# A change to a kernel

A Trainium2 kernel in raw Bass. Each change is traced through the code before it is run; then its result is given, and at the end why.

## The inputs

From the reference program:

~~~python
D_MODEL = 2048
BATCH = 1
SEQ = 512
DEPTH = 2
DEC_BATCH = 8
DEC_SEQ = 8
PAST_LEN = 1024
PAGE_SIZE = 128
N_A_LAYERS = DEPTH // 2
N_B_LAYERS = DEPTH - N_A_LAYERS
D_CONV = D_MODEL
CONV_WIDTH = 3
N_HEADS = 16
Q_LORA_RANK = 512
KV_LORA_RANK = 512
QK_NOPE_DIM = 128
QK_ROPE_DIM = 64
V_HEAD_DIM = 128
D_ATTN = N_HEADS * V_HEAD_DIM
SOFTMAX_SCALE = (QK_NOPE_DIM + QK_ROPE_DIM) ** -0.5
ROPE_THETA = 10000.0
RMS_EPS = 1e-6
Q_BLOCK = 128
kernel_name = "yoco_shortconv_mla_step"
_drawn_inputs = setup_inputs
def setup_inputs(seed: int = 0) -> dict:
    key = jax.random.key(seed)
    ks = jax.random.split(key, 26)
    f32 = jnp.float32
    n_pages = PAST_LEN // PAGE_SIZE
    n_used = DEC_BATCH * n_pages
    n_pool = n_used + max(1, n_used // 4)
    nrm = lambda k, shape, s: jax.random.normal(k, shape, f32) * s
    page_table = jax.random.permutation(ks[0], n_pool)[:n_used].reshape(DEC_BATCH, n_pages).astype(jnp.int32)
    return {
        'x_prompt': nrm(ks[1], (BATCH, SEQ, D_MODEL), 1.0),
        'x_sample': nrm(ks[2], (DEC_BATCH, DEC_SEQ, D_MODEL), 1.0),
        'state_conv': nrm(ks[3], (N_A_LAYERS, DEC_BATCH, CONV_WIDTH - 1, D_CONV), 1.0),
        'cache_ckv': nrm(ks[4], (n_pool, PAGE_SIZE, KV_LORA_RANK), 1.0),
        'cache_kpe': nrm(ks[5], (n_pool, PAGE_SIZE, QK_ROPE_DIM), 1.0),
        'page_table': page_table,
        'c_prompt': nrm(ks[6], (BATCH, D_MODEL), 1.0),
        'c_sample': nrm(ks[7], (DEC_BATCH, D_MODEL), 1.0),
        'w_ada': nrm(ks[8], (DEPTH, D_MODEL, 3 * D_MODEL), 0.5 * D_MODEL ** -0.5),
        'b_ada': nrm(ks[9], (DEPTH, 3 * D_MODEL), 0.02),
        'g_pre': 1.0 + nrm(ks[10], (DEPTH, D_MODEL), 0.02),
        'g_post': 1.0 + nrm(ks[11], (DEPTH, D_MODEL), 0.02),
        'conv_w_in': nrm(ks[12], (N_A_LAYERS, D_MODEL, 4 * D_CONV), D_MODEL ** -0.5),
        'conv_w': nrm(ks[13], (N_A_LAYERS, CONV_WIDTH, D_CONV), CONV_WIDTH ** -0.5),
        'conv_w_out': nrm(ks[14], (N_A_LAYERS, D_CONV, D_MODEL), D_CONV ** -0.5),
        'kv_g_in': 1.0 + nrm(ks[15], (D_MODEL,), 0.02),
        'kv_w_down': nrm(ks[16], (D_MODEL, KV_LORA_RANK + QK_ROPE_DIM), D_MODEL ** -0.5),
        'kv_g_latent': 1.0 + nrm(ks[17], (KV_LORA_RANK,), 0.02),
        'kv_w_up': nrm(ks[18], (KV_LORA_RANK, N_HEADS, QK_NOPE_DIM + V_HEAD_DIM), KV_LORA_RANK ** -0.5),
        'mla_w_in': nrm(ks[19], (N_B_LAYERS, D_MODEL, Q_LORA_RANK + D_ATTN), D_MODEL ** -0.5),
        'mla_g_q': 1.0 + nrm(ks[20], (N_B_LAYERS, Q_LORA_RANK), 0.02),
        'mla_w_uq': nrm(ks[21], (N_B_LAYERS, Q_LORA_RANK, N_HEADS * (QK_NOPE_DIM + QK_ROPE_DIM)), Q_LORA_RANK ** -0.5),
        'mla_w_out': nrm(ks[22], (N_B_LAYERS, D_ATTN, D_MODEL), D_ATTN ** -0.5),
    }
def setup_inputs(seed=0):
    import zlib
    import numpy as np
    out = dict(_drawn_inputs(seed))
    spreads = {}
    factors = {'g_post': 7.071, 'kv_g_in': 2.749, 'kv_g_latent': 2.977, 'mla_g_q': 8.0}
    for name, (base, spread) in spreads.items():
        noise = np.random.default_rng([zlib.crc32(name.encode()), seed]).standard_normal(out[name].shape)
        drawn = base * np.exp(spread * noise) if base else spread * noise
        out[name] = __import__('jax').numpy.asarray(drawn.astype(out[name].dtype))
    for name, factor in factors.items():
        out[name] = (out[name] * factor).astype(out[name].dtype)
    return out
~~~

## The kernel

This version passes the check below. Parts that the changes do not touch are left out, as marked.

~~~python
from contextlib import ExitStack
import numpy as np
import concourse.bass as bass
from concourse import mybir
F32 = mybir.dt.float32
F32R = mybir.dt.float32r
I32 = mybir.dt.int32
ALU = mybir.AluOpType
ACT = mybir.ActivationFunctionType
AX = mybir.AxisListType
P = 128
D = 2048
KT = D // P
TP = 512
NB, NS = 8, 8
TS = NB * NS
T = TP + TS
HALF = T // 2
H = 16
# ... lines 20 to 30 left out
G = 4
QT = TP // P
# ... lines 33 to 42 stand in the diff
AT4 = 4
RG = 32
# ... lines 45 to 47 left out
W_PRE = KT // 2
# ... lines 49 to 51 left out
W_KV = W_PAIR + PROD * (PAIRS - 1)
S_KV = W_PRE + 4 * (UNITS + PAIRS)
RAW_TURNS = W_PRE // 2 + UNITS + 2 + PAIRS - 1
PART_TURNS = 16 * (W_PRE // 2)
# ... lines 56 to 61 left out
W_GRP = W_MLA + 2 * (CT + H) + H // G
W_OUT = W_GRP + 6 * (H // G)
# ... lines 64 to 80 left out
class Chunk:
    def __init__(self, c, k=0, i=None):
        self.c, self.k, self.i = c, k, i
    def __add__(self, d):
        return Chunk(self.c + d, self.k, self.i)
    def at(self, d=0):
        return self.c + d if self.i is None else self.i * self.k + (self.c + d)
    @property
    def slot(self):
        return self.c % 2
    def turns(self):
        first = self.c // 2 + 1 if self.c < W_PRE else (self.c - W_KV) // 2 + (RAW_TURNS + 1)
        return first if self.i is None else self.i * (self.k // 2) + first
    def src(self):
        return self.at() if self.c < W_PRE else self.at(S_KV - W_KV)
def build(nc, wstream, adastream, x_in, small_in, cos_in, sin_in, pages, ptab, wk_in, wv_in,
          y_out, cst_out, ckv_out, kpe_out, rope_park, y_park):
    with ExitStack() as ctx:
# ... lines 99 to 130 left out
        BH, BL = (at(f"b12_{n}", xo + i * HK * HALF, [P, HK, HALF], F32R) for i, n in enumerate(("hi", "lo")))
        WR = at("w_raw", place(2 * CH), [P, 2, CH])
        WH = at("w_hi", place(2 * CH), [P, 2, CH], F32R)
        WL = at("w_lo", place(2 * CH), [P, 2, CH], F32R)
        po = place(2 * KT * T)
        OH = at("operand_hi", po, [P, KT * T], F32R)
        OL = at("operand_lo", po + KT * T, [P, KT * T], F32R)
# ... lines 138 to 143 left out
        QLAT = at("q_lat", po + 14336, [P, CT, NB, P])
# ... lines 145 to 180 left out
        UP = at("u_prompt", uo, [P, TP + 2])
# ... lines 182 to 184 left out
        to = place(3 * T)
# ... lines 186 to 195 left out
        RA11, RA12 = WR[:, 0, :], WR[:, 1, :]
        ZS = [at(f"silu_z{a}", ro + a * HALF, [P, HALF]) for a in range(2)]
        def piece(name, k, low):
            return at(name, po + low * KT * T + k * T + HALF, [P, HALF])
        P1, P5, C12, C22 = ([piece(f"{n}_{u}", k, u == "v") for u in "vu"]
                            for k, n in enumerate(("p1", "p5", "c12", "c22")))
        C21 = [piece(f"c21_{u}", 4 + i, 1) for i, u in enumerate("vu")]
        Y = [piece(f"y{a}", 6 + a, 1) for a in range(2)]
        C11 = [piece(f"c11_{u}", 4 + i, 0) for i, u in enumerate("vu")]
        ADA_THIRD = at("ada_third", po + 4 * T, [P, 4, T])[:, :, HALF:HALF + 2 * P]
        ADA6 = [ADA_RING[:, j, :] for j in range(2)] + [ADA_FIRST[:, j, :] for j in range(4)] + [RA22, RS1]
        ring_slot = [c % 8 if c < FIRST8 else (c - FIRST8) % RING for c in range(8 * ADA0)]
        ring_turn = [ring_slot[:c + 1].count(ring_slot[c]) for c in range(8 * ADA0)]
# ... lines 209 to 216 left out
        PS = ctx.enter_context(nc.psum_tensor("ps", [P, 8, 512], F32))
# ... lines 218 to 227 left out
        def wait(eng, s, value):
            if not isinstance(value, int) or value > 0:
                eng.wait_ge(s, value)
        def summed(n, which):
            return n * 4 + (1, 3, 2, 4)[which - 1]
# ... lines 233 to 241 stand in the diff
        def pair_unit(y, q):
            n = UNITS - 1 + q + y * (PAIRS - 1)
            return n, (q + 1) % 2, n - 2 if q > 1 else UNITS - 1 + y * (PAIRS - 1)
        def pair_raw(y, q, slot):
            return 16 * (RAW_BEFORE[y][slot] + q)
# ... lines 247 to 254 left out
        raw_landed = [sem(f"raw_landed{i}") for i in range(2)]
        w_hi_ready, w_lo_ready, w_used = sem("w_hi_ready"), sem("w_lo_ready"), sem("w_used")
# ... lines 257 to 261 left out
        part_sums, part_copied, part_evac = sem("part_sums"), sem("part_copied"), sem("part_evac")
        t_raw, t_hi, t_lo, pre_copied = (sem(n) for n in ("t_raw", "t_hi", "t_lo", "pre_copied"))
# ... lines 264 to 271 left out
        u_done, z_ready, gate_done = sem("u_done"), sem("z_ready"), sem("gate_done")
# ... lines 273 to 309 left out
        def load_pages(eng, b, dst, lo, hi, landed, used, per=0):
# ... lines 311 to 317 left out
        def _(sp):
            def load_w(n, width=CH):
                if n.i is not None or n.c >= 2:
                    sp.wait_ge(w_lo_ready, n.at(-1))
                src = wstream[bass.ds(n.src(), 1), :, 0:width].rearrange("a p n -> p (a n)")
                sp.dma_start(WR[:, n.slot, 0:width], src).then_inc(raw_landed[n.slot], 16)
            def load_ada(blk, j, dst, landed):
                src = adastream[bass.ds(blk, 1), bass.ds(j, 1), :, :].rearrange("a b p n -> p (a b n)")
                sp.dma_start(dst, src).then_inc(landed, 16)
            sp.dma_start(SM[:, :], small_in).then_inc(small_landed, 16)
            for q in range(4):
                w = KT * T // 4
                sp.dma_start(X[:, q * w:(q + 1) * w], x_in[:, q * w:(q + 1) * w]).then_inc(x_landed[q], 16)
# ... lines 331 to 338 stand in the diff
                    slot = ring_slot[c]
                    if ring_turn[c] > 1:
# ... lines 341 to 347 stand in the diff
                    sp.wait_ge(ada_used, FIRST8)
                    load_part(0, 3, RS1[:, :], a21_landed)
                    load_part(0, 3, RA22[:, :], a22_landed)
            for part, dst, landed in ((0, RA11, raw_landed[0]), (1, RA12, raw_landed[1])):
                sp.wait_ge(w_lo_ready, W_PRE - 1 + part)
                load_part(0, part, dst, landed)
            def load_mod(m, j):
                sp.wait_ge(ada_used, m * 8 + (8 * ADA0 - 2 + (j if j > 2 else (1, 2, 0)[j])))
                blk = m * 2 + (2 * ADA0 + j // 4)
                src = adastream[bass.ds(blk, 1), bass.ds(j % 4, 1), :, :].rearrange("a b p n -> p (a b n)")
                dst = ADA6[j % 3][:, :]
                if j % 3 == 2:
                    if isinstance(m, int) and m == 0:
                        sp.wait_ge(w_used, W_PRE)
                    src, dst = src.rearrange("p (k n) -> p k n", k=4), ADA_THIRD
                sp.dma_start(dst, src).then_inc(ada_landed[j % 3], 16)
            def park_y(m):
# ... lines 365 to 393 stand in the diff
            for q, idx in enumerate((1, 2, 4)):
                for j in ((3, 4, 5), (), (6, 7))[q]:
                    load_mod(m, j)
                if q == 0:
                    sp.wait_ge(y_parked, 32 * m)
                if q == 2:
                    sp.wait_ge(part_sums, summed(UNITS - 1, 4))
                    load_part(UNITS, 0, WR[:, 0, :], raw_landed[0])
                sp.wait_ge(w_used, operand(m, 0, idx).at(1))
                sp.dma_start(B1[:, 4 * q * T:4 * (q + 1) * T], y_park[:, 4 * q * T:4 * (q + 1) * T]).then_inc(x_landed[q], 16)
            sp.wait_ge(w_lo_ready, operand(m, 0, 5).at(1))
# ... lines 405 to 407 left out
            sp.wait_ge(w_lo_ready, operand(m, 0, 6).at(1))
# ... lines 409 to 411 left out
            for i, (unit, part) in enumerate(((UNITS, 1), (UNITS, 3), (UNITS + 1, 0), (UNITS + 1, 1))):
                sp.wait_ge(w_lo_ready, W_PLAIN + i + 1)
# ... lines 414 to 417 left out
            sp.wait_ge(gate_done, KT)
            sp.dma_start(cst_out, CST[:, :]).then_inc(stored, 16)
            def load_pair(y, q, part, dst, landed):
                sp.dma_start(dst, wstream[S_PAIRS[y] + 4 * q + part, :, :]).then_inc(landed, 16)
# ... lines 422 to 431 left out
            def b1_back(first, end):
                c = slice(first * T, end * T)
                sp.dma_start(B1[:, c], y_park[:, c]).then_inc(x_landed[first // 4], 16)
            def pair_loads(y, q):
                n = pair_unit(y, q)[0]
                if q < PAIRS - 1:
# ... lines 438 to 441 left out
                    sp.wait_ge(w_lo_ready, pair_operand(y, q, 4).at(1))
                    load_pair(y, q + 1, 2, RA21[:, :], a21_landed)
                    sp.wait_ge(w_lo_ready, pair_operand(y, q, 5).at(1))
                    load_pair(y, q + 1, 1, RA12, raw_landed[1])
                    park_pair(y, q - 1)
                    sp.wait_ge(w_lo_ready, pair_operand(y, q, 6).at(1))
# ... lines 448 to 450 left out
            for g, idx in enumerate((1, 2)):
                sp.wait_ge(w_used, pair_operand(0, PAIRS - 1, idx).at(1))
# ... lines 453 to 513 left out
            def group_loads(g, n, last):
                for k in range(6):
                    load_w(n + k)
                if last:
                    sp.wait_ge(tables_landed, 48)
                    sp.wait_ge(w_used, W_OUT)
# ... lines 520 to 545 left out
            load_pair(1, 1, 2, RA21[:, :], a21_landed)
            load_pair(1, 1, 3, RS1[:, :], a21_landed)
# ... lines 548 to 557 stand in the diff
            sp.dma_start(YA[:, :], y_park[:, 8 * T:11 * T]).then_inc(x_landed[2], 16)
            sp.dma_start(YM[:, :], y_park[:, 11 * T:12 * T]).then_inc(x_landed[2], 16)
            for g, idx in enumerate((1, 2)):
                sp.wait_ge(w_used, pair_operand(1, PAIRS - 1, idx).at(1))
# ... lines 562 to 573 left out
        def _(pool):
            def rest(n, width=CH):
                pool.wait_ge(w_hi_ready, n.at(1))
# ... lines 577 to 584 stand in the diff
                rest(Chunk(W_KV + 2, 2, i))
                rest(Chunk(W_KV + 3, 2, i))
            rest(Chunk(W_OUT + 1))
# ... lines 588 to 605 left out
        def _(pe):
            def tile(n, p, ready=None, each=None, hi=OH, lo=OL, kts=KT, cols=P, split=2):
                per = kts // split
                last = None
                for q in range(split):
# ... lines 611 to 623 left out
                    pe.wait_ge(w_lo_ready, c.at(1))
# ... lines 625 to 631 left out
            def three_tiles(n, i, ready, each=None):
                for w in (WH, WL):
                    pe.wait_ge(w_hi_ready if w is WH else w_lo_ready, n.at(1))
# ... lines 635 to 648 left out
            def ada_chunk(j, slot, turns, bank, third=False):
                pe.wait_ge(ada_landed[slot], turns * 16)
                for kk in range(2):
                    k = 2 * j + kk
                    for g in range(4):
                        c = 512 * kk + P * g
                        w = ADA_THIRD[:, c // 256, c % 256:c % 256 + P] if third else ADA6[slot][:, c:c + P]
# ... lines 656 to 676 stand in the diff
                for k in range(HK):
                    for x in (hi, lo):
                        pe.matmul(PS[:, bank, 0:HALF], WH[:, c.slot, k * P:(k + 1) * P], x(k),
                                  start=(first and k == 0 and x is hi), stop=False, skip_group_check=True)
                pe.wait_ge(w_lo_ready, c.at(1))
                for k in range(HK):
                    done = pe.matmul(PS[:, bank, 0:HALF], WL[:, c.slot, k * P:(k + 1) * P], hi(k),
                                     start=False, stop=(last and k == HK - 1), skip_group_check=True)
                done.then_inc(w_used, 1)
            def block(kh, a):
                return [lambda k, x=x: x[:, (k + HK * kh) * T + a * HALF:(k + HK * kh) * T + (a + 1) * HALF] for x in (OH, OL)]
            def mixed(kind, kh, a):
                return [lambda k: TH[:, kind, k, :], lambda k: TL[:, k + HK * kh, a, :]]
# ... lines 690 to 696 stand in the diff
                        if j == 0:
# ... lines 698 to 717 stand in the diff
                modulation(2)
                pe.wait_ge(part_copied, copied_to(n, "p1"))
                product(operand(m, u, 3), *B21, a, False, True)
                modulation(3)
                pe.wait_ge(part_evac, evacuated(n, "u2"))
                pe.wait_ge(t_hi, 4)
                pe.wait_ge(t_lo, 5)
                product(operand(m, u, 4), *T_3, b, False, False)
                modulation(4)
                pe.wait_ge(part_copied, copied_to(n, "p5"))
                product(operand(m, u, 5), *B22, c, False, True)
                modulation(5)
                pe.wait_ge(part_evac, evacuated(n, "u3"))
                pe.wait_ge(t_hi, 5)
                pe.wait_ge(t_lo, 6)
                product(operand(m, u, 6), *T_4, b, False, True)
                modulation(6)
# ... lines 735 to 760 left out
            pe.sem_inc(pv_done, BEGUN)
# ... lines 762 to 765 left out
            pe.wait_ge(var_ready, 1)
            for i in range(ADA0):
# ... lines 768 to 782 stand in the diff
            def plain_part(c, banks, blocks, first, split, ready):
                pe.wait_ge(w_hi_ready, c.at(1))
                for (hi, lo), bank, halves_ready in zip(blocks, banks, ready):
# ... lines 786 to 791 left out
                pe.wait_ge(w_lo_ready, c.at(1))
# ... lines 793 to 797 left out
            pe.wait_ge(u_done, KT)
            pe.wait_ge(part_evac, evacuated(UNITS - 2, "c21"))
# ... lines 800 to 812 left out
            def pair_products(y, q):
                n, u, before = pair_unit(y, q)
                a, b, c = (0, 1, 2) if u else (3, 4, 5)
                if q == 1:
                    if y == 0:
                        pe.wait_ge(z_ready, KT)
# ... lines 819 to 824 left out
                pe.wait_ge(part_evac, evacuated(before, "c12"))
# ... lines 826 to 828 left out
                pe.wait_ge(part_evac, evacuated(before, "c21"))
# ... lines 830 to 834 left out
                pe.wait_ge(part_evac, evacuated(n, "u2"))
# ... lines 836 to 840 left out
                pe.wait_ge(part_evac, evacuated(n, "u3"))
# ... lines 842 to 1108 left out
        def _(act):
            def round_w(n, width=CH):
                if n.i is not None or n.c >= 2:
                    act.wait_ge(w_used, n.at(-1))
                act.wait_ge(raw_landed[n.slot], n.turns() * 16)
                act.activation(WH[:, n.slot, 0:width], WR[:, n.slot, 0:width], ACT.Copy).then_inc(w_hi_ready, 1)
# ... lines 1115 to 1121 left out
            for s in (*co["evac"], *wo["evac"], *qa_evac, *z1_evac):
                act.sem_inc(s, BEGUN)
            act.wait_ge(small_landed, 16)
            act.activation(small("c"), small("c"), ACT.Silu).then_inc(silu_c, 1)
# ... lines 1126 to 1132 left out
            def split_high(kh, a, h, done):
                lo = h * (HK // 2)
                dst = part_block(OH, kh, a, lo, HK // 2) if (kh, a) != (0, 1) else BH[:, lo:lo + HK // 2, :]
                act.activation(dst, part_block(B1, kh, a, lo, HK // 2), ACT.Copy).then_inc(done, 1)
            def y_high(kh, a, h):
                group = 2 * kh + h
                act.wait_ge(x_landed[group], 32)
                if group == 3:
                    act.wait_ge(gate_done, KT)
                act.wait_ge(w_used, operand(KT - 1, 0, ((0, 4), (3, 5))[kh][a]).at(1))
                split_high(kh, a, h, y_hi)
            def round_plain(i):
                c = Chunk(W_PLAIN + i)
                act.wait_ge(w_used, c.at(-1))
                act.wait_ge(raw_landed[i % 2], PART_TURNS + 16 * (UNITS + 1 + i // 2))
                act.activation(WH[:, c.slot, :], WR[:, i % 2, :], ACT.Copy).then_inc(w_hi_ready, 1)
            def blocks(kh, a, lo=0, n=HK):
                return X[:, :].rearrange("p (k a n) -> p k a n", a=2, n=HALF)[:, HK * kh + lo:HK * kh + lo + n, a, :]
            def mixed_hi(kind, kh, a, raw, lo=0, n=HK):
                act.wait_ge(t_raw, raw)
                act.activation(TH[:, kind, lo:lo + n, :], blocks(kh, a, lo, n), ACT.Copy).then_inc(t_hi, 1)
            def round_part(c, raw, ready, count):
                act.wait_ge(ready, count)
# ... lines 1156 to 1162 stand in the diff
                if i == 5:
# ... lines 1164 to 1183 stand in the diff
                act.activation(P1[v][:, :], PS[:, a, 0:HALF], ACT.Copy).then_inc(part_copied, 1)
                if first:
                    act.wait_ge(ada_used, 8 * ADA0)
                    mixed_hi(2, 0, 1, 5)
                round_part(operand(m, u, 3), RA12, raw_landed[1], n * 16 + (PART_TURNS + 16))
                act.wait_ge(w_used, operand(m, u, 1).at(1))
                wait(act, part_evac, evacuated(n - 2, "c22"))
# ... lines 1191 to 1196 stand in the diff
                    y_high(0, 0, 0)
                round_part(operand(m, u, 6), RA22[:, :], a22_landed, n * 16 + (A21_TURNS + 16))
                if last:
                    y_high(0, 0, 1)
                if not last:
# ... lines 1202 to 1213 stand in the diff
            unit(KT - 1, 0, last=True)
            y_high(0, 1, 0)
# ... lines 1216 to 1225 left out
            def mixed_out(kind, kh, a, raw):
                act.wait_ge(t_raw, raw)
                act.activation(TH2[:, kind, :, :], part_block(B1, kh, a), ACT.Copy).then_inc(t_hi, 1)
# ... lines 1229 to 1238 left out
            def pair_square(y, q, j, a):
                n = pair_unit(y, q)[0]
                if q == 0:
                    act.wait_ge(w_used, (W_PLAIN, W_OUT)[y] + 3 + j)
                elif j == 0:
                    act.wait_ge(w_used, pair_operand(y, q, 3).at(1))
                    act.wait_ge(part_evac, evacuated(n, "c12"))
                else:
                    act.wait_ge(part_evac, evacuated(n, "c21" if a == 0 else "c22"))
                act.wait_ge((co, wo)[y]["sq_used"][j], q + BEGUN)
                return act.activation(SQ[j][:, a * HALF:(a + 1) * HALF], pair_sources(y, q)[j][a], ACT.Square)
            def pair_scale(y, q, j):
                v = pair_unit(y, q)[1]
                src, dst = pair_sources(y, q)[j], ((C11, C12), (C21, C22))[j]
                n = TP - HALF
                if q == 0:
                    act.wait_ge(gain_ready, y + 1)
                    act.wait_ge(u_done, KT)
# ... lines 1257 to 1364 left out
            def gate_tiles(i, n, between=None):
                for j in range(2):
# ... lines 1367 to 1370 left out
                    dst = B1[:, i * (2 * T) + j * T:i * (2 * T) + (j + 1) * T]
# ... lines 1372 to 1485 left out
        def _(dve):
            steps = [0, None]
            def step(ins):
# ... lines 1489 to 1492 left out
                else:
                    i, per, first = steps[1]
                    dve.wait_ge(dve_step, (i - first) * per + steps[0] if first else i * per + steps[0])
# ... lines 1496 to 1505 left out
            def rstd(k, n, reg):
                r = RS[(reg - 1) % 2]
                dve.wait_ge(stat_done, k)
                dve.tensor_scalar(halves(r[:, :]), PS[:, 6:8, 0:HALF], 1.0 / n, EPS, ALU.mult, ALU.add).then_inc(var_ready, 1)
# ... lines 1510 to 1515 left out
            def mod_turn(n, bank):
                dve.wait_ge(ada_used, n * 8)
                dve.transpose(TURN[:, :, :].rearrange("p a n -> p (a n)"), PS[:, bank, 0:P]).then_inc(ada_turned, 1)
# ... lines 1519 to 1526 left out
            def modulate(tile, k, shift, raw, prompt=True):
# ... lines 1528 to 1531 left out
                step(dve.tensor_tensor(s, s, AT[:, k, 1:NM].unsqueeze(2).broadcast_to([P, NB, NS]), ALU.mult))
                dve.tensor_tensor(s, s, MOD[:, shift + k, 1:NM].unsqueeze(2).broadcast_to([P, NB, NS]), ALU.add).then_inc(raw, 1)
            def rest(k, hi_done, n, ready):
                dve.wait_ge(hi_done, n)
                c = slice(k * T, (k + 1) * T)
                dve.tensor_tensor(OL[:, c], B1[:, c], OH[:, c].bitcast(F32), ALU.subtract).then_inc(ready, 1)
# ... lines 1538 to 1543 stand in the diff
            def mix(out, x, y, lo, n):
                dve.tensor_tensor(blocks(X, *out, lo, n), blocks(X, *x, lo, n), blocks(X, *y, lo, n), ALU.subtract).then_inc(t_raw, 1)
# ... lines 1546 to 1562 left out
            def part_lo(c, raw):
                dve.wait_ge(w_hi_ready, c.at(1))
                dve.tensor_tensor(WL[:, c.slot, :], raw, WH[:, c.slot, :].bitcast(F32), ALU.subtract).then_inc(w_lo_ready, 1)
# ... lines 1566 to 1568 left out
            for q in range(4):
                dve.wait_ge(x_landed[q], 16)
# ... lines 1571 to 1577 stand in the diff
                dve.wait_ge(mod_done, i + 1)
                scale_table(KT + 2 * i, ("gpre", 2 * i), 1.0, 2 * i, 2)
                for k in (2 * i, 2 * i + 1):
                    h = X[:, k * T:(k + 1) * T]
                    step(dve.tensor_tensor(h, h, R0[:, :], ALU.mult))
                    modulate(h, k, 0, h_raw)
                for k in (2 * i, 2 * i + 1):
                    c = slice(k * T, (k + 1) * T)
                    dve.wait_ge(h_hi, k + 1)
                    dve.tensor_tensor(OL[:, c], X[:, c], OH[:, c].bitcast(F32), ALU.subtract).then_inc(h_ready, 1)
# ... lines 1588 to 1593 left out
                if i == 6:
                    mixed_lo(1, 1, 1, 2, 4, 0)
# ... lines 1596 to 1609 stand in the diff
            def conv_state(m):
                copy(CST[:, bass.ds(m * 18, 2)], UP[:, TP:TP + 2])
                copy(CST[:, bass.ds(m * 18 + 2, 16)].rearrange("p (b t) -> p b t", b=NB), US[:, :, NS:NS + 2])
            def conv_tap(m, k):
                cs = toks(ACC[:, TP:T])
                w = SM[:, bass.ds(m * 3 + (_C["cw"][0] + k), 1)]
                if k == 0:
                    dve.tensor_scalar(ACC[:, 0:TP], UP[:, 0:TP], w, None, ALU.mult)
                    step(dve.tensor_scalar(cs, US[:, :, 0:NS], w, None, ALU.mult))
                else:
                    dve.scalar_tensor_tensor(out=ACC[:, 0:TP], in0=UP[:, k:k + TP], scalar=w, in1=ACC[:, 0:TP],
                                             op0=ALU.mult, op1=ALU.add)
                    step(dve.scalar_tensor_tensor(out=cs, in0=US[:, :, k:k + NS], scalar=w, in1=cs,
                                                  op0=ALU.mult, op1=ALU.add))
            def gate(m, a):
                g, o, y = (C21, C22)[a][0], ACC[:, a * HALF:(a + 1) * HALF], Y[a][:, :]
                if a == 0:
                    dve.wait_ge(z_ready, m + 1)
                    if not isinstance(m, int) or m < KT - 1:
                        wait(dve, y_parked, m * 32)
                if isinstance(m, int) and m == KT - 1:
                    dve.wait_ge(w_used, operand(m, 0, 6).at(1))
                    y = B1[:, m * T + a * HALF:m * T + (a + 1) * HALF]
                step(dve.tensor_tensor(o, o, g[:, :], ALU.mult))
                last = dve.tensor_tensor(y, o, ZS[a][:, :], ALU.mult)
                if a:
                    last.then_inc(gate_done, 1)
            def modulation(m):
                dve.wait_ge(mod_done, m + ADA0)
                mod_turn(m + (ADA0 + 1), 6)
                o = _C["bada"][0]
                mod_bias(m + (ADA0 + 1), MOD[:, bass.ds(m * AT4 + 2 * KT, AT4), :],
                         SM[:, bass.ds(m * AT4 + (2 * KT + o), AT4)].unsqueeze(2).broadcast_to([P, AT4, NM]))
# ... lines 1643 to 1649 left out
            def split_low(kh, a, h, rounded, done):
                dve.wait_ge(*rounded)
                lo = h * (HK // 2)
                hi, dst = ((part_block(t, kh, a, lo, HK // 2) for t in (OH, OL)) if (kh, a) != (0, 1)
                           else (t[:, lo:lo + HK // 2, :] for t in (BH, BL)))
                dve.tensor_tensor(dst, part_block(B1, kh, a, lo, HK // 2), hi.bitcast(F32), ALU.subtract).then_inc(done, 1)
# ... lines 1656 to 1658 left out
                dve.wait_ge(t_raw, raws[0])
            def mix_first(y):
# ... lines 1661 to 1667 stand in the diff
                    mixed_lo(1, 1, 1, 3, 7, HK // 2)
                part_sum(RA21[:, :], RA11, RA21[:, :], ALU.subtract, (raw_landed[0], n * 16 + (PART_TURNS + 16)), (part_sums, summed(n, 1)))
                part_sum(RA11, RS1[:, :], RA11, ALU.subtract, (part_sums, summed(n, 3)), (w_lo_ready, operand(m, u, 1).at(1)))
                part_lo(operand(m, u, 2), RA11)
                consume(1)
                part_lo(operand(m, u, 3), RA12)
                part_sum(RA12, RA12, RA11, ALU.subtract, (part_sums, summed(n, 2)), (w_lo_ready, operand(m, u, 3).at(1)))
                if first:
                    mixed_lo(2, 0, 1, 4, 7, 0, HK)
                consume(2)
# ... lines 1678 to 1684 stand in the diff
                    mixed_lo(3, 1, 0, 5, 7, 0, HK)
                consume(3)
                part_lo(operand(m, u, 5), RA12)
# ... lines 1688 to 1691 left out
                dve.tensor_tensor(C22[v][:, :], PS[:, b, 0:HALF], P1[v][:, :], ALU.add).then_inc(part_evac, 1)
# ... lines 1693 to 1697 left out
                dve.wait_ge(part_evac, evacuated(n, "u3"))
                dve.wait_ge(part_copied, copied_to(n, "p5"))
                dve.tensor_tensor(C22[v][:, :], C22[v][:, :], P5[v][:, :], ALU.add).then_inc(part_evac, 1)
                dve.wait_ge(w_used, operand(m, u, 5).at(1))
                dve.tensor_tensor(C12[v][:, :], PS[:, c, 0:HALF], C12[v][:, :], ALU.add).then_inc(part_evac, 1)
# ... lines 1703 to 1709 left out
                dve.tensor_tensor(C21[v][:, :], PS[:, b, 0:HALF], P1[v][:, :], ALU.add).then_inc(part_evac, 1)
                dve.wait_ge(part_evac, evacuated(n, "c21"))
            def from_first(m):
                def consume(slot):
                    if slot == 1:
                        conv_inputs(m)
                    elif slot == 2:
                        conv_state(m)
                        conv_tap(m, 0)
                    elif slot == 3:
                        conv_tap(m, 1)
                    else:
                        conv_tap(m, 2)
                return consume
            def from_second(m):
                def consume(slot):
# ... lines 1726 to 1738 stand in the diff
            gate(KT - 1, 1)
            dve.wait_ge(gate_done, KT)
            part_lo(Chunk(W_PLAIN + 1), WR[:, 1, :])
# ... lines 1742 to 1749 left out
            dve.sem_inc(gain_ready, 1)
# ... lines 1751 to 1777 left out
            def pair_samples(y, q, j):
                dve.wait_ge((co, wo)[y]["evac"][j], q + 1 + BEGUN)
                b = toks((C12, C22)[j][pair_unit(y, q)[1]][:, TP - HALF:HALF])
                dve.tensor_tensor(b, b, AT[:, 2 * q + j, 1:NM].unsqueeze(2).broadcast_to([P, NB, NS]), ALU.mult).then_inc((co, wo)[y]["scaled"][j], 1)
            def pair_sums(y, q):
# ... lines 1783 to 1796 left out
                if q == 1:
                    if y == 0:
                        dve.wait_ge(z_ready, KT)
# ... lines 1800 to 1957 left out
            def group(g):
# ... lines 1959 to 1978 left out
                def sample_query(j):
                    dve.wait_ge(qlat_done, g * G + (j + 1))
                    dst = QLAT[:, :, :, bass.ds(g * (G * NS) + j * NS, NS)]
# ... lines 1982 to 2102 left out
            dve.sem_inc(gain_ready, 1)
# ... lines 2104 to 2129 left out
def kernel(x_prompt, x_sample, state_conv, cache_ckv, cache_kpe, page_table, c_prompt, c_sample,
# ... lines 2131 to 2142 left out
    def chunks(w, kts, cols):
        k, n = w.shape
        a = w.reshape(k // (kts * P), kts, P, n // cols, cols).transpose(3, 0, 2, 1, 4)
        return a.reshape(-1, P, kts * cols)
    def padded(w, tiles):
        a = chunks(w, 2, tiles * P)
        return np.concatenate([a, np.zeros(a.shape[:2] + (CH - a.shape[2],), a.dtype)], axis=2)
    x = np.concatenate([x_prompt[0].T, x_sample.reshape(TS, D).T], axis=1)
    w_in = conv_w_in[0].reshape(D, 4, KT, P)[:, [1, 2, 3, 0]].transpose(0, 2, 1, 3).reshape(D, -1)
# ... lines 2152 to 2160 left out
    mla, turned = chunks(mla_w_in[0], 8, P), chunks(rope, CT, 256)
    before = W_MIX - W_MLA
    mixed = [mla[:before]]
    for g in range(H // G):
        mixed += [mla[before + 4 * g:before + 4 * g + 4], turned[g:g + 1]]
# ... lines 2166 to 2172 stand in the diff
    assert wstream.shape[0] == S_PAIRS[1] + 4 * PAIRS
    ada = np.concatenate([w_ada[0], w_ada[1]], axis=1)
# ... lines 2175 to 2187 left out
        np.eye(P, dtype=np.float32), np.ones((P, P), np.float32), mask, mask8], axis=1)
# ... lines 2189 to 2221 left out
~~~

## The check

Each version is built for the chip and then run in the instruction-level simulator with its race detector on. The run must end, and the outputs must be finite and agree with the reference within bounds. A version can fail by a data race, a semaphore race, a deadlock, NaN or inf, wrong values, a read of memory that it has not written, or a refusal by the build. The simulator fills memory that was never written with NaN and refuses most reads of bytes that still belong to an earlier tile.

## Change 1, to the kernel above

~~~diff
--- before.py
+++ after.py
@@ -33,10 +33,9 @@
 SO_BEGUN = G
 CH = 1024
 CH3 = 2 * 3 * P
-CH2 = 2 * 2 * P
 HK = KT // 2
 PROD = 7
-UNITS = 2 * KT - 1
+UNITS = 2 * KT - 2
 RING = 6
 FIRST8 = 40
 NM = NB + 1
@@ -233,9 +232,11 @@
         def copied_to(n, which):
             return n * 2 + {"p1": 1, "p5": 2}[which]
         def evacuated(n, which):
-            return n * 5 + {"u2": 1, "u3": 2, "c22": 3, "c12": 4, "c21": 5}[which]
+            return (n + 1) * 5 + {"u2": 1, "u3": 2, "c22": 3, "c12": 4, "c21": 5}[which]
+        def unit_number(m, u):
+            return 2 * m + u - 1
         def operand(m, u, idx):
-            c = W_PRE + PROD * u + idx
+            c = W_PRE + PROD * (u - 1) + idx
             return Chunk(c + 2 * PROD * m) if isinstance(m, int) else Chunk(c, 2 * PROD, m)
         def pair_operand(y, q, idx):
             return Chunk((W_PAIR, W_PAIR2)[y] + PROD * (q - 1) + idx)
@@ -331,8 +332,8 @@
             sp.dma_start(PTB[:, :], ptab).then_inc(tables_landed, 16)
             def load_part(unit, part, dst, landed):
                 sp.dma_start(dst, wstream[bass.ds(unit * 4 + (W_PRE + part), 1), :, :].rearrange("a p n -> p (a n)")).then_inc(landed, 16)
-            load_w(Chunk(0), CH2)
-            load_w(Chunk(1), CH2)
+            load_w(Chunk(0))
+            load_w(Chunk(1))
             for i in range(ADA0):
                 for j in range(8):
                     c = 8 * i + j
@@ -341,7 +342,7 @@
                         sp.wait_ge(ada_used, max(d for d in range(c) if ring_slot[d] == slot) + 1)
                     load_ada(2 * i + j // 4, j % 4, ADA6[slot][:, :], ada_landed[slot])
                 if 1 <= i < W_PRE - 1:
-                    load_w(Chunk(i + 1), CH2)
+                    load_w(Chunk(i + 1))
                 if i == 5:
                     sp.wait_ge(var_ready, 1)
                     load_part(0, 2, RA21[:, :], a21_landed)
@@ -365,29 +366,34 @@
                 sp.wait_ge(gate_done, m + 1)
                 for a in range(2):
                     sp.dma_start(y_park[:, bass.ds(m * T + a * HALF, HALF)], Y[a][:, :]).then_inc(y_parked, 16)
-            def unit_loads(m, u):
-                unit = 2 * m + u
+            def unit_loads(m, u, first=False):
+                unit = unit_number(m, u)
                 for j in (() if u else (3, 4, 5)):
                     load_mod(m, j)
                 sp.wait_ge(part_sums, summed(unit, 2))
                 load_part(unit + 1, 3, RS1[:, :], a21_landed)
                 sp.wait_ge(part_sums, summed(unit, 4))
                 load_part(unit + 1, 0, RA11, raw_landed[0])
+                for j in (3, 4, 5) if first else ():
+                    load_mod(m, j)
                 sp.wait_ge(w_lo_ready, operand(m, u, 4).at(1))
                 load_part(unit + 1, 2, RA21[:, :], a21_landed)
                 sp.wait_ge(w_lo_ready, operand(m, u, 5).at(1))
                 load_part(unit + 1, 1, RA12, raw_landed[1])
-                for j in (0, 1, 2) if u else (6, 7):
-                    load_mod(m + u, j)
+                for j in (0, 1, 2) if u and not first else (6, 7):
+                    load_mod(m if first else m + u, j)
                 sp.wait_ge(w_lo_ready, operand(m, u, 6).at(1))
                 load_part(unit + 1, 3, RA22[:, :], a22_landed)
+                for j in (0, 1, 2) if first else ():
+                    load_mod(m + 1, j)
             for j in range(3):
                 load_mod(0, j)
             def conv_loads(m):
                 unit_loads(m, 0)
                 unit_loads(m, 1)
                 park_y(m)
-            conv_loads(0)
+            unit_loads(0, 1, True)
+            park_y(0)
             with sp.Fori(1, KT - 1) as m:
                 conv_loads(m)
             m = KT - 1
@@ -548,10 +554,9 @@
             load_pair(1, 1, 3, RA22[:, :], a22_landed)
             load_w(Chunk(W_OUT + 2))
             load_w(Chunk(W_OUT + 3))
-            sp.wait_ge(w_lo_ready, W_OUT + 3)
-            load_pair(1, 1, 1, RA12, raw_landed[1])
-            sp.wait_ge(w_lo_ready, W_OUT + 4)
-            load_pair(1, 1, 0, RA11, raw_landed[0])
+            for n in (W_OUT + 2, W_OUT + 3):
+                sp.wait_ge(w_lo_ready, n + 1)
+                load_pair(1, 1, n % 2, WR[:, n % 2, :], raw_landed[n % 2])
             for q in range(1, PAIRS):
                 pair_loads(1, q)
             sp.wait_ge(y_parked, pairs_parked(1, PAIRS - 2))
@@ -577,8 +582,8 @@
                 pool.tensor_tensor(WL[:, n.slot, 0:width], WR[:, n.slot, 0:width], WH[:, n.slot, 0:width].bitcast(F32),
                                    ALU.subtract).then_inc(w_lo_ready, 1)
             with pool.Fori(0, W_PRE // 2) as i:
-                rest(Chunk(0, 2, i), CH2)
-                rest(Chunk(1, 2, i), CH2)
+                rest(Chunk(0, 2, i))
+                rest(Chunk(1, 2, i))
             pool.wait_ge(w_lo_ready, W_KV + 2)
             assert (W_PAIR2 - W_KV) % 2
             with pool.Fori(0, (W_PAIR2 - W_KV) // 2 - 2) as i:
@@ -656,21 +661,25 @@
                         last = pe.matmul(PS[32 * g:32 * g + 32, bank, 0:P], small("c", 32 * k, 32), w,
                                          start=(k == 0), stop=(k == KT - 1), skip_group_check=True)
                 last.then_inc(ada_used, 1)
-            def two_tiles(n, i):
+            def four_tiles(n, i):
+                def parts(t):
+                    if t < 2:
+                        return [(PS[:, bank, 0:HALF], slice(a * HALF, (a + 1) * HALF)) for a, bank in enumerate(((5, 1), (2, 7))[t])]
+                    return [(PS[:, t + 1, 0:TP], slice(0, TP)), (PS[:, 7, HALF + (t - 2) * TS:HALF + (t - 1) * TS], slice(TP, T))]
                 for w in (WH, WL):
                     pe.wait_ge(w_hi_ready if w is WH else w_lo_ready, n.at(1))
                     for kk in range(2):
                         k = 2 * i + kk
                         if w is WH:
                             pe.wait_ge(h_ready, k + 1)
-                        for t in range(2):
-                            for a in range(2):
-                                bank = 2 * t + a if t + a < 2 else 7
+                        for t in range(4):
+                            for out, tokens in parts(t):
+                                clears = t < 2 or tokens.start == 0
                                 for x in (OH, OL) if w is WH else (OH,):
-                                    last = pe.matmul(PS[:, bank, 0:HALF], w[:, n.slot, (2 * kk + t) * P:(2 * kk + t + 1) * P],
-                                                     x[:, k * T + a * HALF:k * T + (a + 1) * HALF],
-                                                     start=(w is WH and k == 0 and x is OH),
-                                                     stop=(w is WL and k == KT - 1))
+                                    last = pe.matmul(out, w[:, n.slot, (4 * kk + t) * P:(4 * kk + t + 1) * P],
+                                                     x[:, k * T + tokens.start:k * T + tokens.stop],
+                                                     start=(clears and w is WH and k == 0 and x is OH),
+                                                     stop=(w is WL and k == KT - 1), skip_group_check=True)
                 last.then_inc(w_used, 1)
             def product(c, hi, lo, bank, first, last):
                 pe.wait_ge(w_hi_ready, c.at(1))
@@ -690,7 +699,8 @@
             B11, B21, B22 = block(0, 0), block(1, 0), block(1, 1)
             T_1, T_2, T_3, T_4 = mixed(0, 0, 0), mixed(1, 1, 1), mixed(2, 0, 1), mixed(3, 1, 0)
             def unit(m, u, mods):
-                n = 2 * m + u
+                n = unit_number(m, u)
+                first = isinstance(m, int) and m == 0
                 a, b, c = (0, 1, 2) if u else (3, 4, 5)
                 def modulation(slot):
                     for j in mods[slot]:
@@ -698,20 +708,23 @@
                             pe.wait_ge(ada_turned, m + ADA0)
                         slot = j % 3
                         ada_chunk(j, slot, m * (2 if slot == 2 else 3) + (j // 3 + 1 + ring_slot.count(slot)), 6, slot == 2)
-                if u:
+                if not u:
+                    pe.wait_ge(z_ready, m)
+                    pe.wait_ge(u_done, m)
+                elif not first:
                     pe.wait_ge(u_done, m + 1)
-                else:
-                    wait(pe, z_ready, m)
                 product(operand(m, u, 0), *B11, a, True, False)
                 modulation(0)
                 wait(pe, part_evac, evacuated(n - 2, "c12"))
-                if u and isinstance(m, int) and m == 0:
+                if first:
                     pe.wait_ge(pre_copied, 1)
                 pe.wait_ge(t_hi, 1)
                 pe.wait_ge(t_lo, 3)
                 product(operand(m, u, 1), *T_1, c, True, False)
                 modulation(1)
                 wait(pe, part_evac, evacuated(n - 2, "c21"))
+                if first:
+                    pe.wait_ge(pre_copied, 2)
                 pe.wait_ge(t_hi, 3)
                 pe.wait_ge(t_lo, 4)
                 product(operand(m, u, 2), *T_2, b, True, False)
@@ -768,15 +781,15 @@
                 if i >= 2:
                     pe.wait_ge(ada_turned, i - 1)
                 for j in range(8):
-                    ada_chunk(j, ring_slot[8 * i + j], ring_turn[8 * i + j], 5 + i % 2)
+                    ada_chunk(j, ring_slot[8 * i + j], ring_turn[8 * i + j], (0, 6)[i % 2])
                 if i:
-                    two_tiles(Chunk(i - 1), i - 1)
-            two_tiles(Chunk(W_PRE - 1), W_PRE - 1)
+                    four_tiles(Chunk(i - 1), i - 1)
+            four_tiles(Chunk(W_PRE - 1), W_PRE - 1)
             pe.wait_ge(ada_turned, ADA0)
             def conv_units(m):
                 unit(m, 0, [(), (0, 1, 2), (), (), (), (3, 4, 5), ()])
                 unit(m, 1, [(), (), (), (6, 7), (), (), ()])
-            conv_units(0)
+            unit(0, 1, [(), (0, 1, 2), (), (3, 4, 5), (), (6, 7), ()])
             with pe.Fori(1, KT - 1) as m:
                 conv_units(m)
             unit(KT - 1, 0, [(0, 1, 2), (), (), (3, 4, 5), (), (), (6, 7)])
@@ -1156,7 +1169,7 @@
                 act.wait_ge(w_used, c.at(-1))
                 act.activation(WH[:, c.slot, :], raw, ACT.Copy).then_inc(w_hi_ready, 1)
             for i in range(W_PRE):
-                round_w(Chunk(i), CH2)
+                round_w(Chunk(i))
                 for k in (2 * i, 2 * i + 1):
                     act.wait_ge(h_raw, k + 1)
                     act.activation(OH[:, k * T:(k + 1) * T], X[:, k * T:(k + 1) * T], ACT.Copy).then_inc(h_hi, 1)
@@ -1164,20 +1177,18 @@
                     mixed_hi(0, 0, 0, 1)
                 if i == 6:
                     mixed_hi(1, 1, 1, 3, 0, HK // 2)
-            round_part(operand(0, 0, 0), RA11, raw_landed[0], PART_TURNS + 16)
+            round_part(operand(0, 1, 0), RA11, raw_landed[0], PART_TURNS + 16)
             mixed_hi(1, 1, 1, 6, HK // 2, HK // 2)
             def unit(m, u, first=False, last=False):
-                n = 2 * m + u
+                n = unit_number(m, u)
                 v = 0 if u == 0 else 1
                 a, b, c = (0, 1, 2) if u else (3, 4, 5)
                 round_part(operand(m, u, 1), RS1[:, :], part_sums, summed(n, 1))
-                if u:
+                if u and not first:
                     silu(m)
                 if first:
-                    act.wait_ge(w_used, W_PRE)
-                    for dst, bank in ((C12[1], 1), (C21[1], 2), (C22[1], 7)):
-                        done = act.activation(dst[:, :], PS[:, bank, 0:HALF], ACT.Copy)
-                    done.then_inc(pre_copied, 1)
+                    for dst, bank in ((C12[1], 1), (C22[1], 7)):
+                        act.activation(dst[:, :], PS[:, bank, 0:HALF], ACT.Copy).then_inc(pre_copied, 1)
                 round_part(operand(m, u, 2), RA11, part_sums, summed(n, 2))
                 act.wait_ge(w_used, operand(m, u, 0).at(1))
                 wait(act, part_evac, evacuated(n - 2, "c21"))
@@ -1191,6 +1202,7 @@
                 act.activation(P5[v][:, :], PS[:, c, 0:HALF], ACT.Copy).then_inc(part_copied, 1)
                 if first:
                     mixed_hi(3, 1, 0, 7)
+                    first_gate()
                 round_part(operand(m, u, 4), RA21[:, :], part_sums, summed(n, 3))
                 round_part(operand(m, u, 5), RA12, part_sums, summed(n, 4))
                 if last:
@@ -1202,12 +1214,21 @@
                     round_part(operand(m, u, 7), RA11, raw_landed[0], n * 16 + (PART_TURNS + 32))
             def silu(m):
                 act.wait_ge(w_used, operand(m, 0, 3).at(1))
-                wait(act, gate_done, m)
+                act.wait_ge(gate_done, m)
                 act.activation(ZS[0][:, :], PS[:, 3, 0:HALF], ACT.Silu)
-                act.wait_ge(part_evac, evacuated(2 * m, "c12"))
+                act.wait_ge(part_evac, evacuated(unit_number(m, 0), "c12"))
                 act.activation(ZS[1][:, :], C12[0][:, :], ACT.Silu).then_inc(z_ready, 1)
-            unit(0, 0, first=True)
-            unit(0, 1)
+            def first_gate():
+                n = TP - HALF
+                act.activation(C21[0][:, :], PS[:, 4, 0:HALF], ACT.Copy)
+                act.activation(C22[0][:, 0:n], PS[:, 4, HALF:TP], ACT.Copy)
+                act.activation(C22[0][:, n:HALF], PS[:, 7, HALF + TS:HALF + 2 * TS], ACT.Copy).then_inc(pre_copied, 1)
+                act.activation(ZS[0][:, :], PS[:, 3, 0:HALF], ACT.Silu)
+                act.activation(ZS[1][:, 0:n], PS[:, 3, HALF:TP], ACT.Silu)
+                act.activation(ZS[1][:, n:HALF], PS[:, 7, HALF:HALF + TS], ACT.Silu).then_inc(z_ready, 1)
+            act.wait_ge(w_used, W_PRE)
+            act.activation(C21[1][:, :], PS[:, 2, 0:HALF], ACT.Copy).then_inc(pre_copied, 1)
+            unit(0, 1, first=True)
             with act.Fori(1, KT - 1) as m:
                 unit(m, 0)
                 unit(m, 1)
@@ -1538,6 +1559,7 @@
             for s in (*co["sq_used"], *wo["sq_used"], *qa_sq_used, kv_sq_used, qlat_evac, o_done, olt_evac):
                 dve.sem_inc(s, BEGUN)
             dve.sem_inc(so_evac, SO_BEGUN)
+            dve.sem_inc(part_evac, evacuated(0, "u2") - 1)
             def blocks(t, kh, a, lo, n):
                 return t[:, :].rearrange("p (k a n) -> p k a n", a=2, n=HALF)[:, HK * kh + lo:HK * kh + lo + n, a, :]
             raws = [0]
@@ -1571,7 +1593,7 @@
             for i in range(ADA0):
                 if i:
                     dve.wait_ge(mod_done, i)
-                mod_turn(i + 1, 5 + i % 2)
+                mod_turn(i + 1, (0, 6)[i % 2])
                 bias = small("bada", 0, 2 * KT).rearrange("p (a k) -> p a k", a=2)[:, :, 2 * i:2 * i + 2]
                 mod_bias(i + 1, MOD[:, 0:2 * KT, :].rearrange("p (a k) n -> p a k n", a=2)[:, :, 2 * i:2 * i + 2, :],
                          bias.unsqueeze(3).broadcast_to([P, 2, 2, NM]))
@@ -1596,14 +1618,15 @@
                     part_sum(RS1[:, :], RA21[:, :], RS1[:, :], ALU.add, (a21_landed, A21_TURNS + 32))
             mix_rest(HK // 2, False)
             dve.wait_ge(w_lo_ready, W_PRE)
-            part_lo(operand(0, 0, 0), RA11)
+            part_lo(operand(0, 1, 0), RA11)
             mixed_lo(0, 0, 0, 1, 6, HK // 2)
             mix((1, 0), (1, 0), (1, 1), HK // 2, HK // 2)
             step(dve.memset(UP[:, 0:2], 0.0))
             def conv_inputs(m):
                 so = _C["state"][0]
                 copy(US[:, :, 0:2], SM[:, bass.ds(m * (2 * NB) + so, 2 * NB)].rearrange("p (b t) -> p b t", b=NB))
-                dve.tensor_tensor(UP[:, 2:2 + HALF], PS[:, 0, 0:HALF], C21[1][:, :], ALU.mult)
+                bank = 5 if isinstance(m, int) and m == 0 else 0
+                dve.tensor_tensor(UP[:, 2:2 + HALF], PS[:, bank, 0:HALF], C21[1][:, :], ALU.mult)
                 dve.tensor_tensor(UP[:, 2 + HALF:2 + TP], C12[1][:, 0:TP - HALF], C22[1][:, 0:TP - HALF], ALU.mult)
                 dve.tensor_tensor(US[:, :, 2:2 + NS], toks(C12[1][:, TP - HALF:HALF]), toks(C22[1][:, TP - HALF:HALF]), ALU.mult).then_inc(u_done, 1)
                 dve.wait_ge(u_done, m + 1)
@@ -1661,7 +1684,7 @@
                 dve.wait_ge((y_ready, o_ready)[y], 4)
                 mix_out((0, 0), (0, 1), (0, 0))
             def unit(m, u, consume, last=False, first=False):
-                n, v = 2 * m + u, u
+                n, v = unit_number(m, u), u
                 b, c = (1, 2) if u else (4, 5)
                 part_lo(operand(m, u, 1), RS1[:, :])
                 if first:
@@ -1678,7 +1701,7 @@
                 dve.wait_ge(w_used, operand(m, u, 2).at(1))
                 dve.wait_ge(part_copied, copied_to(n, "p1"))
                 if not u:
-                    wait(dve, z_ready, m)
+                    dve.wait_ge(z_ready, m)
                 dve.tensor_tensor(C12[v][:, :], PS[:, b, 0:HALF], P1[v][:, :], ALU.add).then_inc(part_evac, 1)
                 part_lo(operand(m, u, 4), RA21[:, :])
                 if first:
@@ -1726,13 +1749,26 @@
                     if slot in (1, 3):
                         gate(m, slot // 2)
                 return consume
-            def conv(m, first=False):
-                if first:
-                    dve.wait_ge(pre_copied, 1)
-                unit(m, 0, from_first(m), first=first)
+            def conv(m):
+                unit(m, 0, from_first(m))
                 unit(m, 1, from_second(m))
                 modulation(m)
-            conv(0, True)
+            def from_tiles(slot):
+                if slot == 1:
+                    dve.wait_ge(pre_copied, 3)
+                    conv_inputs(0)
+                elif slot == 2:
+                    conv_state(0)
+                    conv_tap(0, 0)
+                elif slot == 3:
+                    conv_tap(0, 1)
+                    conv_tap(0, 2)
+                else:
+                    dve.wait_ge(pre_copied, 4)
+                    gate(0, 0)
+                    gate(0, 1)
+            unit(0, 1, from_tiles, first=True)
+            modulation(0)
             loop(1, KT - 1, 5, conv)
             unit(KT - 1, 0, from_first(KT - 1), last=True)
             gate(KT - 1, 0)
@@ -2166,7 +2202,7 @@
     mixed.append(mla[before + H:])
     out = chunks(mla_w_out[0], 8, P)
     wstream = np.concatenate([
-        padded(w_in[:, :2 * P], 2), chunks(w_in[:, 2 * P:], 8, P), chunks(conv_w_out[0], 8, P),
+        chunks(w_in[:, :4 * P], 2, 4 * P), chunks(w_in[:, 4 * P:], 8, P), chunks(conv_w_out[0], 8, P),
         padded(kv_w_down[:, :3 * P], 3), chunks(kv_w_down[:, 3 * P:R], 8, P),
         chunks(kv_w_down[:, R:], KT, ROPE), *mixed, groups,
         out[[0, 2, 1, 3]], out[4:]])
~~~

### Trace

1. The diff, in order.
 - Constants: `CH2` goes, `UNITS` drops from 31 to 30.
 - Helpers: `evacuated` gains 5, `unit_number = 2m+u-1` appears, `operand` shifts by -7.
 - SP: preliminary chunks are loaded at width 1024. `unit_loads` gets a `first` form. The W_OUT loads follow chunk parity.
 - Pool: full-width rests.
 - PE: `four_tiles` uses banks 5,1,2,7,3,4; ada banks become 0/6; `unit` has new waits.
 - ACT: split `pre_copied`, new `first_gate`.
 - DVE: `part_evac` starts at 5, bank 5 in `conv_inputs`, new `from_tiles`.
 - Host: the first four tiles become eight chunks.

2. Stream layout. `chunks(w_in[:, :4*P], 2, 4*P)` gives 2048/256 = 8 chunks of 2*512 = 1024 columns. Tile t of row block kk sits at `(4*kk+t)*P`, which the matmul reads. The remaining 60 tiles times 2 K halves are 120 chunks = 4*30. `load_part` index 8 + 4*unit + part starts at chunk 8, tiles 0 and 1 of m=1. That is unit (0,1), number 0. `S_KV` = 8 + 4*(30+PAIRS) follows.

3. Operand numbers. Unit (0,1): 8..14. Unit (1,0): 8-7+14 = 15..21. Unit (15,0): 211..217, so 218 chunks = 8 + 7*30. A register form with u = 0 has c = 1+idx, below W_PRE up to idx 6, where `turns()` and `src()` would choose the other branch. The printed operand users take only `.at` and `.slot`, and 14m is even, so slot parity holds.

4. Written bits in bank 7. At k=0 the t=1, a=1 matmul starts columns 0:288 and clears the bank. Then t=2 writes 288:352 and t=3 writes 352:416 with `clears` False. Their bits are clear, so they overwrite first and accumulate afterwards. The Trainium skill (PSUM) permits disjoint columns in one bank with `first_mm` only on the first matmul. Banks 3 and 4 get a start at `tokens.start == 0`, N=512, exactly one bank. Each tile's OH, OL and WL passes all land. This closes.

5. Bank sharing in the prologue. Does `rstd` reading banks 6:8 meet these writes? `pe.wait_ge(var_ready, 1)` precedes the loop. Ada i=2 rewrites bank 0 after `ada_turned` 1, so the turn of i=0 is done. Unit (0,1) product 0 writes bank 0 after `ada_turned, ADA0`. Modulation stays on bank 6.

6. Unit (0,1) over the banks ACT still reads. Order is a=0, c=2, b=1. ACT copies bank 2 after `w_used, W_PRE` and raises `pre_copied` to 1; PE waits 1 before bank 2. The bank 1 copy gives 2, waited before product 2. The bank 7 copy gives 3. `first_gate` reads banks 4, 7, 3, which unit (0,1) never writes. Unit (1,0) writes 3, 5, 4 after `z_ready` 1, raised by the last ACT read, and `u_done` 1, raised after DVE's read of bank 5. No collision.

7. Data meaning. t0 is in bank 5 and C12[1], t1 in C21[1] and C22[1]; `conv_inputs(0)` multiplies 5 by C21[1] and C12[1] by C22[1], t0*t1 per half. z (t2) is bank 3 plus bank 7 288:352; the gate (t3) is bank 4 plus 352:416. Column split n = 512-288 = 224, and 224+64 = 288. The copies match `gate`, which reads `(C21, C22)[a][0]` and ZS.

8. Reuse of C?[1]. Unit (0,1) now evacuates into the very buffers `conv_inputs(0)` reads. DVE runs `consume(1)`, which ends with `dve.wait_ge(u_done, m + 1)`, before writing `C12[v]` after consume(2); C22 and C21 come later. C21[0] and C22[0] are read by `gate` under `pre_copied` 4 and overwritten only in unit (1,0) on the same queue. The pieces lie inside OH/OL, whose prologue readers are finished at `w_used` W_PRE.

9. ZS is now written earlier, at `ro`, whose placement is left out. It comes after `w_used` W_PRE, so every product with R0 has been consumed through `h_ready`. What else lies at `ro` is not printed.

10. `part_evac`. The initial 5 makes evacuated(-1,"c12") = 4, c21 = 5, c22 = 3 true for n=1; for n=0 the values -1, 0, -2 are skipped by `wait`. First real u2 is 5+1 = 6 = evacuated(0,"u2"). Middle trip m=7, u=0: n=13, n-2=11, c12 waits 64, reached by unit (6,0)'s own evacuation. The last unit is n=29 = UNITS-1, which meets `pair_unit`.

11. Deadlock around the ada loads. j=3,4,5 wait for `ada_used` 65, 66, 67, met by modulation(1). SP issues them after `summed(0,4)`, needed also for operand 5, and no printed part-sum line depends on modulation(3). j=6,7 wait 68, 69, met by modulation(3). SP has by then loaded unit 1's RS1, RA11, RA21, RA12. The m=1 loads wait 71, 72, 70, met by modulation(5), total 72. `park_y(0)` waits `gate_done` 1, which needs ACT's `first_gate`, itself behind `t_raw` 7 and `w_used` of operand 1. No cycle.

12. Modulation and gate counters. DVE `modulation(0)` waits `ada_used` 72. PE at m=1 waits `ada_turned` 9. `silu(1)` waits `gate_done` 1; `gate(1,0)` waits `z_ready` 2 and `y_parked` 32. The prologue replaces 3 tap and 2 gate steps by the same 5.

13. Parity. Every later chunk index moves by 7, so slots flip. The old tail loaded RA12 after `W_OUT + 3`, making W_OUT+2 odd. It is now even, and the loop loads part 0 into slot 0 after its own chunk is done, then part 1. For `load_w(W_KV)`, now slot 1, the wait `w_lo_ready >= W_KV-1` covers operand 5, the last reader of RA12. `turns()` counts from W_KV, valid for either parity because both raw slots have RAW_TURNS = 4+30+2+PAIRS-1 loads before it. `round_plain` separates `i % 2` from `c.slot`.

14. One open line: `RAW_BEFORE[y][slot]` is left out. Between W_KV and W_PAIR2 the number of chunks is odd, so the slot holding one more load changes from 0 to 1. A formula by slot adjusts; a fixed pair would not. The printed text does not decide it.

15. Preliminary widths agree on SP, ACT and Pool, all 1024, so no unwritten column of WH or WL is read.

16. Weighing. No printed line gives a fault. The riskiest new access is the reuse of C?[1] and banks 1, 2, 5 within the first unit, closed by `pre_copied` 1/2, the `u_done` wait inside `conv_inputs`, and `z_ready`/`u_done` before unit (1,0). The remaining doubt is the parity flip in the unprinted raw counts. A pass is the forecast.

Verdict before the run: it passes the check (chance of passing: 79 in 100).

### Result

The version failed with a semaphore race.

~~~text
SemaphoreRace: DVE (I-15586) increments semaphore 103:w_lo_ready from 354 to 355 and is not ordered after SP (I-1647)'s wait for it >= 354, which can be met by Pool (I-2443) (incremented it to 354) and also by this update: on hardware the wait may pass after either.
~~~

## Trying a fix

The message names SP's wait `w_lo_ready >= 354`, Pool's increment to 354 and DVE's to 355. If `W_OUT` is 350, as the left-out constants likely give, the wait is the new loop's second, for chunk `W_OUT + 3`. Pool's increment is that chunk's rest, and DVE's is the low part of pair operand 0, chunk 354. The old code issued part 0 into `RA11` last, after `W_OUT + 4`, so landing, rounding and DVE's update all followed the wait. The loop now issues part 0 after 353. ACT's rounding needs that landing and, by `round_part`, `w_used` of 353 only, so DVE may increment before Pool's last rest. SP could then overwrite `RA12` too early. Part 0 must again follow 354. One wait before both loads restores this. The prologue has this load order too, but there `dve.wait_ge(w_lo_ready, W_PRE)` guards DVE.

~~~diff
--- before.py
+++ after.py
@@ -555,7 +555,7 @@
             load_w(Chunk(W_OUT + 2))
             load_w(Chunk(W_OUT + 3))
-            for n in (W_OUT + 2, W_OUT + 3):
-                sp.wait_ge(w_lo_ready, n + 1)
-                load_pair(1, 1, n % 2, WR[:, n % 2, :], raw_landed[n % 2])
+            sp.wait_ge(w_lo_ready, W_OUT + 4)
+            load_pair(1, 1, 0, RA11, raw_landed[0])
+            load_pair(1, 1, 1, RA12, raw_landed[1])
             for q in range(1, PAIRS):
                 pair_loads(1, q)
~~~

DVE's 355 needs ACT's rounding, which needs part 0 landed, which SP issues only after its wait for 354. Both raw slots are free by then, and no load count changes. Pool's last rests depend on neither part, so no cycle appears. DVE's reaching 355 also suggests that the left-out `RAW_BEFORE` count for slot 0 is not too high. The main risk is a fault in the second pair phase, which the stopped run had not yet executed. Chance of passing: 85 in 100.

The patched version passed the check.

The run confirms that loading part 0 after `W_OUT + 4` clears the race; the patched version was not run on a chip. The patch cures the fault and gives up loading part 0 beside Pool's last rest. "Part 0 must again follow 354" is too strong: a DVE wait for `W_OUT + 4` before its first pair increment would also order it. That the pair operands use `round_part`, and that `W_OUT` is 350, were guesses at left-out lines.

## Why change 1 failed

The settled rule for a wait for at least a count decides the case. An uncounted increment is safe when it is ordered after the wait, or after the increments that the wait counted. It races only when it is ordered after neither.

The earlier kernel met the first condition: it loaded part 1 into `RA12` first, and part 0 only after the `W_OUT + 4` wait. The prologue meets the second through its wait for `W_PRE` on DVE.

The `w_used` wait in `round_part` supplies neither. `c.at(-1)` is a count, so it covers chunks up to the one two before `c`, the last user of the same slot. PE's use of that chunk does not need Pool's low part of the chunk in between. The fault therefore concerns more than the checker: an early pass would let part 1 land in `RA12` while Pool may still read it.

The trace in hindsight. Step 13 reached the right lines and the right parity, then stopped early: "the loop loads part 0 into slot 0 after its own chunk is done, then part 1." It tested whether each raw slot was free to overwrite, and did not ask what swapping the two loads does to the semaphore itself.

The printed code showed the difference. The removed lines issued `RA12` first and `RA11` after `W_OUT + 4`. The new loop issues `RA11` with a `w_lo_ready` wait still ahead. `part_lo` ends in `.then_inc(w_lo_ready, 1)`, so the load of part 0 can start a chain that increments the very semaphore SP is about to wait on.

Step 16's "No printed line gives a fault" is false for the same reason, and its riskiest place, the reuse inside the first unit, was not the one that failed. The recounted values in steps 3, 10 and 11 hold. Step 14's doubt about the raw counts is not what the message reports, and the patched version passed without a change to them.

To carry over. When a load moves ahead of a wait on a counting semaphore, check whether it lets a consumer make an increment that the wait does not count and that is ordered neither after the wait nor after the increments that the wait counts, as well as whether the buffers are free.
